# A change to a kernel

A Trainium2 kernel in raw Bass. Each change is traced through the code before it is run; then its result is given, and at the end why.

## The inputs

From the reference program:

~~~python
D_MODEL = 1024
BATCH = 1
SEQ = 256
DEPTH = 1
D_MIX = D_MODEL
D_POOL = D_MIX // 2
D_ATTN = D_MIX - D_POOL
POOL_WINDOWS = (2, 4, 8, 16)
N_POOL_GROUPS = len(POOL_WINDOWS)
POOL_GROUP_DIM = D_POOL // N_POOL_GROUPS
HEAD_DIM = 64
N_HEADS = D_ATTN // HEAD_DIM
DILATION_PAIRS = ((128, 1), (512, 4), (2048, 16))
Q_BLOCK = 128
D_PROJ_IN = D_POOL + 3 * D_ATTN
D_FF = 2816
N_MOD = 9
EPS = 1e-6
DEPTH_2 = 2
N_MIXERS = 2
N_HEADS_2 = D_MODEL // HEAD_DIM
MIX_WIDTH = N_HEADS_2 * HEAD_DIM
N_KV_A = max(1, N_HEADS_2 // 8)
N_KV_B = max(1, N_HEADS_2 // 4)
WINDOW = 128
MOBA_BLOCK = 256
MOBA_TOPK = 3
MOBA_Q_CHUNK = 16
ROPE_THETA = 10000.0
NORM_EPS = 1e-5
NEG = -1e30
N_LAYERS_A = (DEPTH_2 + 1) // 2
N_LAYERS_B = DEPTH_2 // 2
IN_A = 2 * MIX_WIDTH + 2 * N_KV_A * HEAD_DIM
IN_B = 2 * MIX_WIDTH + 2 * N_KV_B * HEAD_DIM
_drawn_inputs = setup_inputs
def setup_inputs(seed=0):
    out = dict(first_inputs(seed))
    for name, value in second_inputs(seed + 1).items():
        if name != "x":
            out[name + "_2"] = value
    return out
def setup_inputs(seed=0):
    import zlib
    import numpy as np
    out = dict(_drawn_inputs(seed))
    spreads = {}
    factors = {'b_ada': 2.69,
     'g_ffn1': 7.367,
     'g_mix': 4.872,
     'pool_scale': 5.284,
     'g_ffn2': 7.279,
     'norm_g_2': 8.0,
     'sinks_a_2': 5.317,
     'final_g_2': 2.943}
    for name, (base, spread) in spreads.items():
        noise = np.random.default_rng([zlib.crc32(name.encode()), seed]).standard_normal(out[name].shape)
        drawn = base * np.exp(spread * noise) if base else spread * noise
        out[name] = jnp.asarray(drawn.astype(out[name].dtype))
    for name, factor in factors.items():
        out[name] = (out[name] * factor).astype(out[name].dtype)
    return out
~~~

## The kernel

This version passes the check below. Parts that the changes do not touch are left out, as marked.

~~~python
from contextlib import ExitStack
import numpy as np
import concourse.bass as bass
from concourse import mybir
F32 = mybir.dt.float32
F32R = mybir.dt.float32r
ALU = mybir.AluOpType
ACT = mybir.ActivationFunctionType
AX_X = mybir.AxisListType.X
P = 128
S = 256
D = 1024
DC = D // P
F = 2816
UC = 256
UNIT = DC * UC
FB = F // UC
# ... lines 18 to 21 left out
SCALE = HD ** -0.5
MOD_UNITS = 9 * D // UC
MOD_START = 2 * D // UC
SW = 384
C_IDENT, C_ROT, C_DIST, C_MULT, C_WIN, C_CAUSAL = 0, 128, 256, 640, 1024, 1408
# ... lines 27 to 49 left out
        out[:, C_COUNT + 16 * g:C_COUNT + 16 * (g + 1)] = w / np.minimum(np.arange(16) + 1, w)
    return out
# ... lines 52 to 65 stand in the diff
            for i in range(1, 4):
                order += [f"Q{i}", f"TPV{i - 1}", "ROTQ", f"Z{i}", f"SC{i}"]
            order += ["OUTA", "TPV3", "OUTB", "OUT1", "OUT2", "OUT3"]
        for what in order:
# ... lines 70 to 72 left out
            if kind in ("U", "K", "V", "KV", "Q", "Z", "W"):
                st.update(job=True, p=p, first=p == first_job)
# ... lines 75 to 82 left out
                    u += 1
            elif kind in ("ROTK", "ROTQ"):
# ... lines 85 to 92 stand in the diff
                y += 2
            elif kind in ("OUTA", "OUTB", "OUT"):
                st["u"] = u
                st["first_y"] = first_y
                if kind != "OUTA":
# ... lines 98 to 101 left out
        for st, after in zip(steps, steps[1:]):
            st["next"] = after
        if name == "pool":
            u += 3 * FB
        plans[name] = steps
# ... lines 107 to 112 stand in the diff
def build(nc, x, c, w_ada, b_ada, g_ffn1, w1_gate, w1_up, w1_down, g_mix, w_in, w_pool, pool_scale, w_out,
          g_ffn2, w2_gate, w2_up, w2_down, g_final, norm_g_2, w_in_a_2, sinks_a_2, w_in_b_2, w_out_2,
          final_g_2, shape_consts, out):
    with ExitStack() as ctx:
        def sb(name, shape, dt=F32):
            return ctx.enter_context(nc.sbuf_tensor(name, shape, dt))
        def sem(name):
            return ctx.enter_context(nc.semaphore(name))
# ... lines 121 to 123 left out
        ada = sb("ada", [P, 2, DC, UC])
        macc = sb("macc", [P, 2, UC])
# ... lines 126 to 150 left out
        ones = sb("ones", [P, P])
# ... lines 152 to 155 left out
        cT = sb("cT", [P, DC])
# ... lines 157 to 170 left out
        acc = [ctx.enter_context(nc.psum_tensor(f"acc{i}", [P, 512], F32)) for i in range(4)]
        sc = [ctx.enter_context(nc.psum_tensor(f"sc{i}", [P, 512], F32)) for i in range(2)]
        tp0 = ctx.enter_context(nc.psum_tensor("tp0", [P, 512], F32))
        stat = ctx.enter_context(nc.psum_tensor("stat", [P, 512], F32))
# ... lines 175 to 178 left out
        mod0_ps, mod1_ps, mod2_ps = sc[1][:, 0:16], stat[:, S:S + 4], sc[0][:, 0:4]
        rope_c, rope_s = tn[:, 0:2], tn[:, 2:4]
        rowsA = kd[0:72, 0, 0:P]
        rowsB = kd[0:60, 1, 0:P]
# ... lines 183 to 190 left out
        c_mul = cT[:, :].unsqueeze(2).to_broadcast([P, DC, UC])
# ... lines 192 to 199 left out
        rows_in = sem("rows_in")
        x_in = sem("x_in")
        ada0_in = [sem(f"ada0_in{s}") for s in range(5)]
        ada_in = [sem(f"ada_in{s}") for s in range(2)]
        set_done = sem("set_done")
        rows_t = sem("rows_t")
        gains_done = sem("gains_done")
# ... lines 207 to 212 stand in the diff
        res_done = sem("res_done")
        sq_done = sem("sq_done")
# ... lines 215 to 233 left out
        sm_read = sem("sm_read")
# ... lines 235 to 259 left out
        w_ada_v = by_chunk(w_ada[0])
# ... lines 261 to 271 left out
        def head_place(mixer, local):
            kv = {"pool": local // 2, "window": local // 8, "causal": local // 4}[mixer]
            v = {"pool": local, "window": local // 8, "causal": local // 4}[mixer]
            return local % 2, kv, HD * v
        @block.sync
        def _(sp):
            def load_unit(u, view, add=0, reps=None):
                if u >= NS or reps is not None:
# ... lines 280 to 330 stand in the diff
                            continue
                        n = st["i"] if st["kind"] != "OUTB" else 0
                        if st["kind"] in ("OUTB", "OUT"):
                            load_unit(st["u"], out_w[name][:, :, n * UC:(n + 1) * UC])
                        else:
# ... lines 336 to 342 stand in the diff
                    sp.dma_start(sinks[:, :], sinks_a_2.to_broadcast([P, 16])).then_inc(late_in, 16)
            for j in range(4):
                sp.wait_ge(res_out, j + 1)
                sp.dma_start(out[0].rearrange("(b p) n -> p b n", p=P)[:, :, j * UC:(j + 1) * UC],
                             xo[:, :, j * UC:(j + 1) * UC]).then_inc(out_sent, 16)
            sp.wait_ge(out_sent, 64)
        @block.gpsimd
        def _(pool):
            steps = [0]
            def link(ins):
                steps[0] += 1
# ... lines 354 to 371 stand in the diff
                slope = 2.0 ** (-8.0 * (h + 1) / 8)
                link(nc.gpsimd.tensor_scalar(alibi[:, h % 2], consts[:, C_DIST:C_DIST + SW], -slope, None, ALU.mult))
                nc.gpsimd.tensor_tensor(alibi[:, h % 2], alibi[:, h % 2], consts[:, C_MULT:C_MULT + SW],
                                        ALU.add).then_inc(alibi_done, 1)
            def pooling(g):
                src = tmp[:, g]
                own = tmp[:, g, 8:8 + S]
                for i in range(g + 1):
                    to = pw[:, i % 2]
                    link(nc.gpsimd.tensor_tensor(to[:, 8:8 + S], src[:, 8:8 + S], src[:, 8 - 2 ** i:8 - 2 ** i + S],
                                                 ALU.add))
                    src = to
                win = src[:, 8:8 + S]
                link(nc.gpsimd.tensor_scalar(win, win, 1.0 / 2 ** (g + 1), None, ALU.mult))
                link(nc.gpsimd.tensor_tensor(win[:, 0:16], win[:, 0:16],
                                             consts[:, C_COUNT + 16 * g:C_COUNT + 16 * (g + 1)], ALU.mult))
                ins = nc.gpsimd.tensor_tensor(own, win, own, ALU.subtract)
                ins.then_inc(pooled, 1)
                pool.wait_ge(pooled, g + 1)
            pool.wait_ge(tables_in, 16)
            bias(0)
            bias(1)
            pool.wait_ge(hlo_done, FB)
            link(nc.gpsimd.memset(tmp[:, :, 0:8], 0.0))
            for st in PLANS["pool"]:
                if st["kind"] == "U":
                    pool.wait_ge(job_out, st["p"] + 1)
                    pooling(2 * st["i"])
                    pooling(2 * st["i"] + 1)
# ... lines 401 to 410 stand in the diff
                if u >= UNITS:
                    return
                n = 16 * (u // NS + 1)
                act.wait_ge(landed[u % NS], n + 16 * reps if reps is not None else n)
                nc.scalar.activation(whi[:, u % NS], raw[:, u % NS], ACT.Copy).then_inc(hi_done, 1)
# ... lines 416 to 423 left out
            def deviation(k):
                act.wait_ge(ss_done, DC * (k + 1))
                eps = tiny[:, 0:1] if k <= 3 else tiny[:, 1:2]
                nc.scalar.activation(std[:, :], ss_ps, ACT.Sqrt, bias=eps, scale=1.0 / D).then_inc(std_done, 1)
            def norm_high(k):
                for m in range(DC):
# ... lines 430 to 435 stand in the diff
                pair = bank[:, :].rearrange("p (b n) -> p b n", b=2)
                kind, i, mixer = st["kind"], st["i"], st["mixer"]
                if kind == "U":
                    ins = nc.scalar.activation(tmp[:, 2 * i:2 * i + 2, 8:8 + S], pair, ACT.Copy)
                elif kind == "K":
                    to = kd[:, 2 * i:2 * i + 2] if mixer == "pool" else kraw[:, :, :]
                    ins = nc.scalar.activation(to, pair, ACT.Copy)
                elif kind == "V":
                    ins = nc.scalar.activation(vv[:, :, UC * i:UC * (i + 1)], pair, ACT.Copy)
                elif kind == "KV":
# ... lines 446 to 448 left out
                elif kind == "Q":
                    ins = nc.scalar.activation(qT[:, :, :] if mixer == "pool" else qraw[:, :, :], pair, ACT.Copy,
                                               scale=SCALE)
# ... lines 452 to 455 left out
                else:
                    if i:
                        act.wait_ge(ylo_done, st["y"])
                    for n in range(2):
                        ch = 48 + 2 * i + n
# ... lines 461 to 464 left out
                if kind == "W":
                    act.wait_ge(job_out, st["p"] + 1)
                    nc.scalar.activation(yhi[:, 2 * i:2 * i + 2], kraw[:, :, :], ACT.Copy).then_inc(yhi_done, 1)
                else:
                    high(st["u"] + NS)
            def duplicate(st):
                act.wait_ge(rope_done, st["r"] + 1)
                for half in range(2):
                    for src in range(2):
                        if st["mixer"] == "window":
                            to, of = kd[64 * half:64 * half + 64, src], kraw[64 * src:64 * src + 64, 0]
                        else:
                            to, of = kd[64 * half:64 * half + 64, src::2], kraw[64 * src:64 * src + 64, :]
# ... lines 478 to 491 left out
            def probabilities(st, n):
                h = st["h"] + n
                act.wait_ge(tp_done, h + 1)
                nc.scalar.activation(probT[:, h % 2], tp[h % 2][:, 0:SW], ACT.Copy).then_inc(pt_done, 1)
            def outputs(st, early):
# ... lines 497 to 499 left out
                for n in range(2):
# ... lines 501 to 503 left out
                    nc.scalar.activation(yhi[:, y_chunk(st, n)], og[:, g % 2], ACT.Copy).then_inc(yhi_done, 1)
            def mixer(name):
                before = None
                for st in PLANS[name]:
# ... lines 508 to 523 left out
                    elif st["kind"] in ("OUTB", "OUT"):
# ... lines 525 to 527 left out
                        else:
                            k = MIX_NORM[name] + 1
                            act.wait_ge(delta, DC * RESIDUAL[k] + 2 * j + 2)
                            if j == 0:
# ... lines 532 to 537 stand in the diff
                done = (FB * 3 - 1) * f
                def silu(i, reps=None):
                    add = reps if reps is not None else 0
                    if n0 + i > 0:
                        act.wait_ge(hid_done, n0 + i + add)
                    nc.scalar.activation(silu_g, sc[0][:, :].rearrange("p (b n) -> p b n", b=2),
                                         ACT.Silu).then_inc(silu_done, 1)
                def hidden_high(i, reps=None):
                    act.wait_ge(hid_done, n0 + i + 1 + (reps if reps is not None else 0))
                    nc.scalar.activation(hhi[:, :, :], hidden, ACT.Copy).then_inc(hhi_done, 1)
# ... lines 548 to 553 left out
                with act.Fori(0, FB - 1) as j:
                    u = base + 2
# ... lines 556 to 561 left out
                    hidden_high(1, reps=j)
                    high(u + 5, reps=j)
# ... lines 564 to 580 stand in the diff
            high(2)
            ffn(0)
# ... lines 583 to 605 left out
            nc.scalar.activation(fst[:, 1], fst[:, 0], ACT.Sqrt, bias=tiny[:, 1:2], scale=1.0 / D).then_inc(fstd_done, 1)
        @block.vector
        def _(dve):
# ... lines 609 to 613 left out
            def low(u, reps=None):
                if u >= UNITS:
                    return
                dve.wait_ge(hi_done, u + 1 + (3 * reps if reps is not None else 0))
                nc.vector.tensor_tensor(wlo[:, u % NS], raw[:, u % NS], whi[:, u % NS].bitcast(F32),
                                        ALU.subtract).then_inc(lo_done, 1)
            def residual(k, chunks=range(DC)):
                for m in chunks:
# ... lines 622 to 626 left out
                    else:
                        gate = mod[:, 40 + m:41 + m] if k == 2 else gate_h[:, k // 2, m:m + 1]
# ... lines 629 to 631 left out
            def normalise(k):
                dve.wait_ge(std_done, k + 1)
                link(nc.vector.reciprocal(rstd[:, :], std[:, :]))
                for m in range(DC + 1):
                    if m < DC:
                        if k == 3:
                            nc.vector.scalar_tensor_tensor(out=hT[:, m], in0=hT[:, m], scalar=norm_gain(k, m),
                                                           in1=rstd[:, :], op0=ALU.mult,
                                                           op1=ALU.mult).then_inc(res_done, 1)
# ... lines 641 to 643 left out
                        nc.vector.scalar_tensor_tensor(out=tn[:, m % 4], in0=hT[:, m], scalar=norm_gain(k, m),
                                                       in1=rstd[:, :], op0=ALU.mult, op1=ALU.mult).then_inc(t_done, 1)
                    if m > 0 and k != 3:
                        n = m - 1
                        dve.wait_ge(nhi_done, DC * tnum[k] + n + 1)
                        nc.vector.scalar_tensor_tensor(out=nlo[:, n], in0=tn[:, n % 4], scalar=norm_shift(k, n),
# ... lines 650 to 666 stand in the diff
                return nc.vector.scalar_tensor_tensor(
                    out=coefA[:, k], in0=mod[:, 24 * k + 8:24 * k + 16], scalar=1.0,
                    in1=gainT[:, gain_col[k]:gain_col[k] + 8], op0=ALU.add, op1=ALU.mult)
            def job(st):
# ... lines 671 to 675 left out
                elif st["kind"] == "Q" and st["next"]["kind"] in ("TPV", "ROTK") or st["kind"] == "Z":
# ... lines 677 to 679 left out
            def rope(st):
# ... lines 681 to 684 left out
                if one:
                    src, ps = kraw[:, 0], rot_ps[:, 0:S]
                    a, b, to, co, si = rope_c[:, 0], rope_s[:, 0], kraw[:, 0], cos1, sin1
                else:
                    src = kraw[:, :, :] if st["kind"] == "ROTK" else qraw[:, :, :]
                    ps = rot_ps[:, :].rearrange("p (b n) -> p b n", b=2)
                    a, b, co, si = rope_c, rope_s, cos2, sin2
                    to = kraw[:, :, :] if st["kind"] == "ROTK" else qT[:, :, :]
                nc.vector.tensor_tensor(a, src, co, ALU.mult).then_inc(dve_step, 1)
# ... lines 694 to 696 left out
                nc.vector.tensor_tensor(to, a, b, ALU.add).then_inc(rope_done, 1)
            def masked_max(st, n):
# ... lines 699 to 704 left out
                else:
                    at = C_WIN if st["mixer"] == "window" else C_CAUSAL
# ... lines 707 to 711 left out
                ins.then_inc(sm_read, 1)
                dve.wait_ge(sm_read, h + 1)
                if st["mixer"] == "window":
                    head = st["local"] + n
                    nc.vector.tensor_scalar(nm[:, s], mx[:, s], sinks[:, head:head + 1], -1.0, ALU.max,
                                            ALU.mult).then_inc(nm_done, 1)
                else:
                    nc.vector.tensor_scalar(nm[:, s], mx[:, s], -1.0, None, ALU.mult).then_inc(nm_done, 1)
# ... lines 720 to 730 left out
            def outputs(st):
                for n in range(2):
# ... lines 733 to 742 left out
                    ch = y_chunk(st, n)
# ... lines 744 to 746 left out
            def mixer(name):
                before, query = None, None
                for st in PLANS[name]:
# ... lines 750 to 771 left out
                    elif kind == "TPV":
# ... lines 773 to 775 left out
                    elif kind in ("OUTB", "OUT"):
                        if name != "causal":
                            residual(MIX_NORM[name] + 1, range(2 * st["i"], 2 * st["i"] + 2))
# ... lines 779 to 784 stand in the diff
            def gate(st):
                dve.wait_ge(job_out, st["p"] + 1)
                pair = acc[st["p"] % 2][:, :].rearrange("p (b n) -> p b n", b=2)
                nc.vector.scalar_tensor_tensor(out=sz[:, :, :], in0=sz[:, :, :], scalar=1.0, in1=pair, op0=ALU.add,
                                               op1=ALU.mult).then_inc(z_done, 1)
            def ffn(f):
                base, n0 = FFN_UNIT[f], FB * f
                done = (FB * 3 - 1) * f
                up_ps = sc[1][:, :].rearrange("p (b n) -> p b n", b=2)
                def hidden_product(i, reps=None):
                    add = reps if reps is not None else 0
                    dve.wait_ge(silu_done, n0 + i + 1 + add)
                    if n0 + i > 0:
                        dve.wait_ge(hlo_done, n0 + i + add)
                    nc.vector.tensor_tensor(hidden, silu_g, up_ps, ALU.mult).then_inc(hid_done, 1)
                def hidden_low(i, reps=None):
                    dve.wait_ge(hhi_done, n0 + i + 1 + (reps if reps is not None else 0))
                    nc.vector.tensor_tensor(hlo[:, :, :], hidden, hhi[:, :, :].bitcast(F32),
                                            ALU.subtract).then_inc(hlo_done, 1)
                low(base + 3)
                dve.wait_ge(ffn_used, done + 2)
# ... lines 806 to 813 stand in the diff
                    dve.wait_ge(ffn_used, 3 * j + (done + 4))
                    hidden_product(1, reps=j)
                    low(u + 4, reps=j)
# ... lines 817 to 831 stand in the diff
                low(base + 3 * FB + 2)
            nc.vector.memset(tiny[:, 0:1], EPS1)
# ... lines 834 to 837 left out
            nc.vector.tensor_copy(gainT[:, :], sc[0][:, 128:188]).then_inc(gains_done, 1)
            dve.wait_ge(c_done, 1)
# ... lines 840 to 845 stand in the diff
            link(coefficient(0))
# ... lines 847 to 853 left out
            dve.wait_ge(mod_done, 32)
# ... lines 855 to 864 left out
            nc.vector.tensor_reduce(fst[:, 0], fss[:, :, :], AX_X, ALU.add).then_inc(fsum_done, 1)
# ... lines 866 to 874 left out
        def _(pe):
            mm = nc.tensor.matmul
            def split_product(to, stat_hi, stat_lo, mov_hi, mov_lo, first, last):
                mm(to, stat_hi, mov_hi, start=first, stop=False, skip_group_check=True)
                mm(to, stat_hi, mov_lo, start=False, stop=False, skip_group_check=True)
                return mm(to, stat_lo, mov_hi, start=False, stop=last, skip_group_check=True)
            def sum_squares(k, m):
# ... lines 882 to 890 stand in the diff
                hi, lo = rows8(whi, slot), rows8(wlo, slot)
                order = [(m, ch) for m in chunks for ch in range(DC)]
                if k is not None:
                    order = [(m, ch) for ch in range(DC) for m in chunks]
                for m, ch in order:
                    if k is not None and m == 0:
                        pe.wait_ge(nlo_done, DC * tnum[k] + ch + 1)
                    at = slice(m * P, (m + 1) * P)
                    ins = split_product(bank[:, m * S:(m + 1) * S], hi[:, ch, at], lo[:, ch, at],
                                        nhi[:, ch], nlo[:, ch], ch == 0 and (k is None or m == 0), ch == DC - 1)
                return ins
            def project_rows(bank, slot, col, width, at0):
                hi, lo = rows8(whi, slot), rows8(wlo, slot)
                for b in range(2):
                    for ch in range(DC):
                        tok = slice(b * P, (b + 1) * P)
                        to = bank[:, at0 + b * width:at0 + (b + 1) * width]
# ... lines 908 to 948 left out
            def rotate(st):
# ... lines 950 to 954 left out
                if st["kind"] == "ROTK" and st["mixer"] == "window":
                    mm(rot_ps[:, 0:S], rotation, kraw[:, 0], start=True, stop=True).then_inc(rot_done, 1)
                else:
                    src = kraw if st["kind"] == "ROTK" else qraw
                    mm(rot_ps[:, :], rotation, src[:, :, :].rearrange("p b n -> p (b n)"), start=True,
                       stop=True).then_inc(rot_done, 1)
# ... lines 961 to 967 stand in the diff
                for n in heads:
                    h = st["h"] + n
                    half, kv, _ = head_place(st["mixer"], st["local"] + n)
                    if h >= 2:
                        pe.wait_ge(sm_read, h - 1)
                    part = slice(64 * half, 64 * half + 64)
                    mm(sc[h % 2][:, 0:P], qT[part, n // 2, 0:P], kd[part, kv, 0:P], start=True, stop=True)
                    mm(sc[h % 2][:, P:SW], qT[part, n // 2, P:S], kd[part, kv, :], start=True,
# ... lines 976 to 984 left out
            def values(st, n):
                h, g = st["h"] + n, st["g"] + n // 2
                half, _, col = head_place(st["mixer"], st["local"] + n)
# ... lines 988 to 991 left out
                to = o_ps[n // 2]
# ... lines 993 to 1008 left out
            def y_ready(st, ch):
                pe.wait_ge(ylo_done, st["first_y"] + (ch // 2 + 1 if ch < 4 else ch - 1)
                           if st["mixer"] == "pool" else st["first_y"] + ch + 1)
            def out_product(st, j, m, chunks, first, last):
                hi, lo = rows8(whi, st["u"] % NS), rows8(wlo, st["u"] % NS)
                at = slice(m * P, (m + 1) * P)
# ... lines 1015 to 1020 left out
            def out_rows(st, j, b, chunks, last):
                hi, lo = rows8(whi, st["u"] % NS), rows8(wlo, st["u"] % NS)
                tok = slice(b * P, (b + 1) * P)
                to = acc[j][:, b * S:(b + 1) * S]
# ... lines 1025 to 1032 left out
            def residual_rows(j):
                for b in range(2):
                    for n in range(2):
                        at = b * S + n * P
# ... lines 1037 to 1079 left out
            def mixer(name):
                before = None
                for st in PLANS[name]:
# ... lines 1083 to 1085 left out
                    elif kind in ("ROTK", "ROTQ"):
                        rotate(st)
                    elif kind == "SC":
                        scores(st, (2, 3) if before["kind"] == "Z" else range(4))
                    elif kind == "TPV":
                        attend(st, before["kind"] == "Q")
# ... lines 1092 to 1097 stand in the diff
            def ffn(f):
                base, n0, k = FFN_UNIT[f], FB * f, FFN_NORM[f]
                def gate(u, i, reps=None, norm=None):
                    add = reps if reps is not None else 0
                    pe.wait_ge(lo_done, u + 1 + 3 * add)
                    if n0 + i > 0:
                        pe.wait_ge(silu_done, n0 + i + add)
                    project(sc[0], u % NS, norm).then_inc(ffn_used, 1)
                def up(u, i, reps=None):
                    add = reps if reps is not None else 0
                    pe.wait_ge(lo_done, u + 1 + 3 * add)
                    if n0 + i > 0:
                        pe.wait_ge(hid_done, n0 + i + add)
                    project(sc[1], u % NS).then_inc(ffn_used, 1)
                def down(u, i, reps=None):
                    add = reps if reps is not None else 0
                    hi, lo = rows2(whi, u % NS), rows2(wlo, u % NS)
                    pe.wait_ge(lo_done, u + 1 + 3 * add)
                    pe.wait_ge(hlo_done, n0 + i + 1 + add)
                    for m in range(DC):
                        for n in range(2):
                            at = slice(m * P, (m + 1) * P)
                            ins = split_product(acc[m // 2][:, (m % 2) * S:(m % 2 + 1) * S], hi[:, n, at], lo[:, n, at],
                                                hhi[:, n], hlo[:, n], False, False)
                        yield m, ins
                gate(base, 0, norm=k)
# ... lines 1124 to 1129 stand in the diff
                    for m, ins in down(base + 4, 0, reps=j):
# ... lines 1131 to 1143 stand in the diff
                sum_squares(k + 1, DC - 2)
                sum_squares(k + 1, DC - 1)
            pe.wait_ge(consts_in, 16)
            pe.wait_ge(rows_in, 128)
            nc.tensor.transpose(sc[0][:, 0:72], rowsA, ident[0:72, 0:72]).then_inc(rows_t, 1)
            nc.tensor.transpose(sc[0][:, 128:188], rowsB, ident[0:60, 0:60]).then_inc(rows_t, 1)
            pe.wait_ge(x_in, 16)
            for m in range(DC):
                for b in range(2):
                    at = (m % 2) * S + b * P
# ... lines 1154 to 1168 stand in the diff
            pe.wait_ge(tables_in, 16)
            mixer("pool")
# ... lines 1171 to 1186 left out
        for st in PLANS[name]:
# ... lines 1188 to 1210 left out
~~~

## The check

Each version is built for the chip and then run in the instruction-level simulator with its race detector on. The run must end, and the outputs must be finite and agree with the reference within bounds. A version can fail by a data race, a semaphore race, a deadlock, NaN or inf, wrong values, a read of memory that it has not written, or a refusal by the build. The simulator fills memory that was never written with NaN and refuses most reads of bytes that still belong to an earlier tile.

## Change 1, to the kernel above

~~~diff
--- before.py
+++ after.py
@@ -52,14 +52,16 @@
 MIX_NORM = {"pool": 1, "window": 4, "causal": 5}
 def mixer_plan():
     u, p, r, h, g, y, z = 3 * FB, 0, 0, 0, 0, 0, 0
+    mods = MOD_START
     plans = {}
     for name in ("pool", "window", "causal"):
         steps = []
         first_job, first_head, first_pair, first_y, first_rot = p, h, g, y, r
         if name == "pool":
-            order = ["U0", "U1", "MOD28", "K0", "K1", "V0", "V1", "Q0", "SC0",
-                     "W0", "W1", "MAC30", "MAC31", "Q1", "TPV0", "SC1",
-                     "OUTA", "TPV1", "OUTB", "MOD30", "MAC32", "MAC33", "OUT1", "OUT2", "MOD32", "OUT3"]
+            order = ["U0", "U1", "K0", "MAC20", "K1", "V0", "MOD20", "V1", "MAC22", "Q0", "SC0",
+                     "W0", "W1", "MOD22", "MAC24", "Q1", "TPV0", "SC1",
+                     "OUTA", "TPV1", "OUTB", "MOD24", "MAC26", "OUT1", "MOD26", "MAC28", "OUT2",
+                     "MOD28", "MAC30", "OUT3", "MOD30"]
         else:
             order = ["KV0", "Q0"] if name == "window" else ["K0", "V0", "Q0"]
             order += ["ROTK", "ROTQ", "Z0", "SC0"]
@@ -85,8 +87,11 @@
                 st.update(r=r, p=p - 1 if kind == "ROTQ" else first_job)
                 r += 1
             elif kind == "SC":
-                st.update(h=h, local=h - first_head, rots=r)
+                st.update(h=h, local=h - first_head, rots=r, mods=mods)
                 h += 4
+            elif kind == "MOD":
+                st["h"] = h
+                mods = i + 2
             elif kind == "TPV":
                 st.update(h=first_head + 4 * i, g=g, y=y, local=4 * i)
                 g += 2
@@ -107,6 +112,15 @@
     assert u == 3 * FB + 12 + 3 * FB + 13 + 14
     return plans, u
 PLANS, UNITS = mixer_plan()
+ADA_SLOT = {a: 1 if 9 <= a < 20 else a % 2 for a in range(MOD_START, MOD_UNITS)}
+def ada_landings(a):
+    return 16 * sum(ADA_SLOT[n] == ADA_SLOT[a] for n in range(MOD_START, a + 1))
+def by_act(a):
+    return a % 3 != 2 if a < MOD_START else 20 <= a < 32 and a % 2 == 1
+def products(a, act):
+    return sum(by_act(n) == act for n in range(a + 1))
+def slot_before(a):
+    return max([n for n in range(MOD_START, a) if ADA_SLOT[n] == ADA_SLOT[a]], default=-1) + 1
 FFN_UNIT = (0, 3 * FB + 12)
 FFN_NORM = (0, 2)
 RESIDUAL = {1: 0, 2: 1, 3: 2, 5: 3}
@@ -207,6 +221,7 @@
         c_done = sem("c_done")
         x_t = sem("x_t")
         prod_done = sem("prod_done")
+        aprod_done = sem("aprod_done")
         macc_done = sem("macc_done")
         mod_cols = sem("mod_cols")
         mod_done = sem("mod_done")
@@ -280,51 +295,62 @@
                     sp.wait_ge(lo_done, u - NS + 1 + (3 * reps if reps is not None else 0))
                 sp.dma_start(raw[:, u % NS, :].rearrange("p (c n) -> p c n", c=view.shape[1]),
                              view).then_inc(landed[u % NS], 16)
-            def load_ada(a, col, reps=None):
-                if a >= 10 or reps is not None:
-                    sp.wait_ge(macc_done, a - 9 + (2 * reps if reps is not None else 0))
-                sp.dma_start(ada[:, a % 2], w_ada_v[:, :, bass.ds(col, UC)]).then_inc(ada_in[a % 2], 16)
+            def load_ada(a, reps=None):
+                col = a * UC if reps is None else reps * UC + a * UC
+                if slot_before(a):
+                    sp.wait_ge(macc_done, slot_before(a) + (reps if reps is not None else 0))
+                sp.dma_start(ada[:, ADA_SLOT[a]], w_ada_v[:, :, bass.ds(col, UC)]).then_inc(ada_in[ADA_SLOT[a]], 16)
+            sp.dma_start(rowsB[52:60, :], c.rearrange("a (k p) -> (a k) p", p=P)).then_inc(rows_in, 16)
+            sp.dma_start(rowsB[0:8, :], g_ffn1.rearrange("a (k p) -> (a k) p", p=P)).then_inc(rows_in, 16)
             sp.dma_start(consts[:, 0:P], shape_consts[:, 0:P]).then_inc(consts_in, 16)
             sp.dma_start(rowsA, b_ada.rearrange("a (k p) -> (a k) p", p=P)).then_inc(rows_in, 16)
             sp.dma_start(xo[:, :, :], x[0].rearrange("(b p) n -> p b n", p=P)).then_inc(x_in, 16)
             for a in range(MOD_START):
                 if a >= 5:
-                    sp.wait_ge(mod_cols, a - 4)
+                    sp.wait_ge(macc_done, a - 4)
                 sp.dma_start(start_slots[a % 5], w_ada_v[:, :, a * UC:(a + 1) * UC]).then_inc(ada0_in[a % 5], 16)
-                if a == 5:
-                    sp.wait_ge(mod_cols, 4)
+                if a == 6:
+                    sp.wait_ge(macc_done, 4)
                     load_unit(0, ffn_w[0][0][:, :, 0:UC])
-            sp.wait_ge(mod_cols, 5)
+            sp.wait_ge(macc_done, 5)
             load_unit(1, ffn_w[0][1][:, :, 0:UC])
-            sp.wait_ge(mod_cols, MOD_START)
+            sp.wait_ge(macc_done, 6)
+            load_ada(8)
+            sp.wait_ge(macc_done, MOD_START)
             for f in range(2):
                 base = FFN_UNIT[f]
                 gate, up, down = ffn_w[f]
                 if f == 1:
                     load_unit(base, gate[:, :, 0:UC])
                     load_unit(base + 1, up[:, :, 0:UC])
+                    load_ada(32)
+                    load_ada(33)
                 first = f == 0
                 if first:
                     sp.dma_start(rows8(raw, 2), gate[:, :, UC:2 * UC]).then_inc(landed[2], 16)
+                    load_ada(9)
                     load_unit(3, up[:, :, UC:2 * UC])
                     load_unit(4, down[:, 0:2, :])
-                    load_ada(8, 8 * UC)
-                    load_ada(9, 9 * UC)
                     sp.dma_start(consts[:, P:C_END], shape_consts[:, P:C_END]).then_inc(tables_in, 16)
-                with sp.Fori(1 if first else 0, FB - 1) as j:
-                    u = base + 2
-                    load_unit(u, gate[:, :, bass.ds(j * UC + UC, UC)], reps=j)
-                    load_unit(u + 1, up[:, :, bass.ds(j * UC + UC, UC)], reps=j)
-                    load_unit(u + 2, down[:, bass.ds(j * 2, 2), :], reps=j)
-                    if first:
-                        load_ada(8, j * 2 * UC + 8 * UC, reps=j)
-                        load_ada(9, j * 2 * UC + 9 * UC, reps=j)
+                for start, end in ((1, FB - 1),) if first else ((0, 2), (2, FB - 1)):
+                    with sp.Fori(start, end) as j:
+                        u = base + 2
+                        load_unit(u, gate[:, :, bass.ds(j * UC + UC, UC)], reps=j)
+                        load_unit(u + 1, up[:, :, bass.ds(j * UC + UC, UC)], reps=j)
+                        load_unit(u + 2, down[:, bass.ds(j * 2, 2), :], reps=j)
+                        if first:
+                            load_ada(10, reps=j - 1)
+                    if end == 2:
+                        load_ada(34)
+                        load_ada(35)
+                if first:
+                    load_ada(19)
                 load_unit(base + 32, down[:, 2 * (FB - 1):2 * FB, :])
                 if first:
-                    load_ada(28, 28 * UC)
-                    load_ada(29, 29 * UC)
+                    load_ada(20)
                     sp.dma_start(wpool[:, :, :], w_pool[0].rearrange("g c d -> c g d")).then_inc(wpool_in, 16)
-                    ada_after = {3 * FB + 2: (30, 31), 3 * FB + 9: (32, 33), 3 * FB + 11: (34, 35)}
+                    ada_after = {3 * FB + 1: (21,), 3 * FB + 5: (22, 23), 3 * FB + 8: (24, 25), 3 * FB + 9: (26, 27),
+                                 3 * FB + 10: (28, 29), 3 * FB + 11: (30, 31)}
                 for name in ("pool",) if first else ("window", "causal"):
                     for st in PLANS[name]:
                         if "u" not in st or st["kind"] == "OUTA":
@@ -336,7 +362,7 @@
                             at = first_col[name][st["kind"]] + n * UC
                             load_unit(st["u"], in_w[name][:, :, at:at + UC])
                         for a in ada_after.get(st["u"], ()):
-                            load_ada(a, a * UC)
+                            load_ada(a)
                 if first:
                     sp.dma_start(fgain[:, :], final_g_2.rearrange("(a n) -> a n", a=1).to_broadcast([P, D])
                                  ).then_inc(late_in, 16)
@@ -354,18 +380,23 @@
                 ins.then_inc(pool_step, 1)
                 pool.wait_ge(pool_step, steps[0])
             def product(a, reps=None):
-                n = 16 * ((a - MOD_START) // 2 + 1)
-                pool.wait_ge(ada_in[a % 2], n + 16 * reps if reps is not None else n)
-                nc.gpsimd.tensor_tensor(ada[:, a % 2], ada[:, a % 2], c_mul, ALU.mult).then_inc(prod_done, 1)
+                to = ada[:, ADA_SLOT[a]]
+                pool.wait_ge(ada_in[ADA_SLOT[a]], ada_landings(a) + (16 * reps if reps is not None else 0))
+                nc.gpsimd.tensor_tensor(to, to, c_mul, ALU.mult).then_inc(prod_done, 1)
             nc.gpsimd.memset(ones[:, :], 1.0).then_inc(set_done, 1)
             nc.gpsimd.memset(zero_r[:, :].bitcast(F32), 0.0).then_inc(set_done, 1)
             nc.gpsimd.memset(pw[:, :, :], 0.0).then_inc(set_done, 1)
             pool.wait_ge(c_done, 1)
+            for a in range(MOD_START):
+                if not by_act(a):
+                    pool.wait_ge(ada0_in[a % 5], 16 * (a // 5 + 1))
+                    nc.gpsimd.tensor_tensor(start_slots[a % 5], start_slots[a % 5], c_mul,
+                                            ALU.mult).then_inc(prod_done, 1)
             product(8)
             product(9)
             with pool.Fori(0, FB - 1) as j:
                 product(10, reps=j)
-                product(11, reps=j)
+            product(20)
             def bias(h):
                 if h >= 2:
                     pool.wait_ge(sm_read, h - 1)
@@ -401,10 +432,10 @@
                 elif st["kind"] == "SC":
                     for h in range(max(2, 4 * st["i"]), 4 * st["i"] + 4):
                         bias(h)
-                elif st["kind"] == "MAC":
+                elif st["kind"] == "MAC" and st["i"] > 20:
                     product(st["i"])
-            product(34)
-            product(35)
+            for a in range(32, MOD_UNITS):
+                product(a)
         @block.scalar
         def _(act):
             def high(u, reps=None, by=None):
@@ -430,6 +461,16 @@
                     act.wait_ge(t_done, DC * tnum[k] + m + 1)
                     nc.scalar.activation(nhi[:, m], tn[:, m % 4], ACT.Identity,
                                          bias=norm_shift(k, m)).then_inc(nhi_done, 1)
+            def product(a):
+                if a < MOD_START:
+                    to = start_slots[a % 5]
+                    act.wait_ge(ada0_in[a % 5], 16 * (a // 5 + 1))
+                else:
+                    to = ada[:, ADA_SLOT[a]]
+                    act.wait_ge(ada_in[ADA_SLOT[a]], ada_landings(a))
+                for ch in range(DC):
+                    ins = nc.scalar.activation(to[:, ch], to[:, ch], ACT.Copy, scale=cT[:, ch:ch + 1])
+                ins.then_inc(aprod_done, 1)
             def job(st):
                 act.wait_ge(job_done, st["p"] + 1)
                 bank = acc[st["p"] % 2]
@@ -532,6 +573,8 @@
                                 load_sqrt(k)
                             squares(k, range(2 * j, 2 * j + 2))
                         high(st["u"] + NS)
+                    elif st["kind"] == "MAC":
+                        product(st["i"] + 1)
                     before = st
             def ffn(f):
                 base, n0 = FFN_UNIT[f], FB * f
@@ -564,17 +607,23 @@
                 load_sqrt(FFN_NORM[f] + 1)
                 squares(FFN_NORM[f] + 1)
                 high(base + 3 * FB + 2)
-            act.dma_start(rowsB[52:60, :], c.rearrange("a (k p) -> (a k) p", p=P)).then_inc(rows_in, 16)
-            for at, g in ((0, g_ffn1), (8, g_mix), (16, g_ffn2), (32, norm_g_2), (48, pool_scale)):
+            for at, g in ((8, g_mix), (16, g_ffn2), (32, norm_g_2), (48, pool_scale)):
                 rows = g.rearrange("a (k p) -> (a k) p", p=P)
                 act.dma_start(rowsB[at:at + rows.shape[0], :], rows).then_inc(rows_in, 16)
             act.dma_start(rowsB[24:32, :], g_final.rearrange("(k p) -> k p", p=P)).then_inc(rows_in, 16)
             act.wait_ge(gains_done, 2)
             nc.scalar.activation(cT[:, :], gainT[:, 52:60], ACT.Silu).then_inc(c_done, 1)
             act.wait_ge(set_done, 4)
+            act.wait_ge(c_done, 1)
             load_sqrt(0)
+            product(0)
+            product(1)
             squares(0)
+            product(3)
             deviation(0)
+            product(4)
+            product(6)
+            product(7)
             high(0)
             norm_high(0)
             high(1)
@@ -650,17 +699,20 @@
                                                        in1=nhi[:, n].bitcast(F32), op0=ALU.add,
                                                        op1=ALU.subtract).then_inc(nlo_done, 1)
             def reduce_products(a, reps=None):
-                n = a - MOD_START + 1
-                dve.wait_ge(prod_done, n + (2 * reps if reps is not None else 0))
-                dve.wait_ge(mod_cols, a - 1 + (2 * reps if reps is not None else 0))
-                nc.vector.tensor_reduce(macc[:, a % 2], ada[:, a % 2].rearrange("p c n -> p n c"), AX_X,
+                add = reps if reps is not None else 0
+                dve.wait_ge(aprod_done if by_act(a) else prod_done, products(a, by_act(a)) + add)
+                slot = a % 2 if a < MOD_START else ADA_SLOT[a]
+                last = max([n for n in range(a) if (n % 2 if n < MOD_START else ADA_SLOT[n]) == slot], default=-1)
+                if last >= 0:
+                    dve.wait_ge(mod_cols, last + 1 + add)
+                src = start_slots[a % 5] if a < MOD_START else ada[:, slot]
+                nc.vector.tensor_reduce(macc[:, slot], src.rearrange("p c n -> p n c"), AX_X,
                                         ALU.add).then_inc(macc_done, 1)
             def mod_out(a, count=2, reps=None):
                 n = 2 * count
-                add = 2 * reps if reps is not None else 0
-                dve.wait_ge(mod_cols, a + count + add)
-                ps = mod0_ps if a == 0 else mod2_ps if 28 <= a < 34 else mod1_ps
-                at = 2 * a if reps is None else reps * 4 + 2 * a
+                dve.wait_ge(mod_cols, a + count + (reps if reps is not None else 0))
+                ps = mod0_ps if a == 0 else (mod2_ps if 20 <= a < 32 or a == 34 else mod1_ps)[:, 0:n]
+                at = 2 * a if reps is None else reps * 2 + 2 * a
                 nc.vector.tensor_tensor(mod[:, bass.ds(at, n)], ps, biasT[:, bass.ds(at, n)],
                                         ALU.add).then_inc(mod_done, count)
             def coefficient(k):
@@ -779,6 +831,7 @@
                         low(st["u"] + NS)
                     elif kind == "MAC":
                         reduce_products(st["i"])
+                        reduce_products(st["i"] + 1)
                     elif kind == "MOD":
                         mod_out(st["i"])
                     before = st
@@ -806,8 +859,14 @@
                 hidden_product(0)
                 low(base + 4)
                 hidden_low(0)
-                reduce_products(34 if f else 8)
-                reduce_products(35 if f else 9)
+                if f == 0:
+                    reduce_products(8)
+                    reduce_products(9)
+                    mod_out(8, 1)
+                else:
+                    reduce_products(32)
+                    reduce_products(33)
+                    mod_out(32)
                 with dve.Fori(0, FB - 1) as j:
                     u = base + 2
                     low(u + 3, reps=j)
@@ -817,15 +876,17 @@
                     hidden_low(1, reps=j)
                     low(u + 5, reps=j)
                     if f == 0:
-                        mod_out(8, reps=j)
+                        mod_out(9, 1, reps=j)
                         reduce_products(10, reps=j)
-                        reduce_products(11, reps=j)
                 if f == 1:
+                    reduce_products(34)
+                    reduce_products(35)
                     mod_out(34)
                     dve.wait_ge(mod_done, MOD_UNITS)
                     link(nc.vector.tensor_scalar(gate_h[:, 1], mod[:, 64:72], 0.5, None, ALU.mult))
                 else:
-                    dve.wait_ge(mod_done, 28)
+                    mod_out(19, 1)
+                    dve.wait_ge(mod_done, 20)
                     nc.vector.tensor_scalar(gate_h[:, 0], mod[:, 16:24], 0.5, None, ALU.mult)
                     link(coefficient(1))
                 residual(FFN_NORM[f] + 1)
@@ -840,6 +901,8 @@
             for m in range(DC):
                 dve.wait_ge(x_t, 2 * (m // 2) + 2)
                 nc.vector.tensor_copy(hT[:, m], acc[m // 2][:, (m % 2) * S:(m % 2 + 1) * S]).then_inc(res_done, 1)
+            for a in range(MOD_START):
+                reduce_products(a)
             low(0)
             mod_out(0, MOD_START)
             dve.wait_ge(mod_done, MOD_START)
@@ -882,9 +945,10 @@
                 pe.wait_ge(sq_done, DC * k + m + 1)
                 mm(ss_ps, ones[:, :], sq[:, m % 4], start=(m == 0), stop=(m == DC - 1)).then_inc(ss_done, 1)
             def mod_sum(a, to, reps=None):
-                pe.wait_ge(macc_done, a - MOD_START + 1 + (2 * reps if reps is not None else 0))
+                pe.wait_ge(macc_done, a + 1 + (reps if reps is not None else 0))
+                slot = a % 2 if a < MOD_START else ADA_SLOT[a]
                 for n in range(2):
-                    ins = mm(to[:, n:n + 1], macc[:, a % 2, n * P:(n + 1) * P], ones[:, 0:1],
+                    ins = mm(to[:, n:n + 1], macc[:, slot, n * P:(n + 1) * P], ones[:, 0:1],
                              start=True, stop=True)
                 ins.then_inc(mod_cols, 1)
             def project(bank, slot, k=None, chunks=(0, 1)):
@@ -961,7 +1025,7 @@
             def scores(st, heads):
                 if st["mixer"] == "pool":
                     pe.wait_ge(job_out, st["jobs"])
-                    pe.wait_ge(mod_done, 30)
+                    pe.wait_ge(mod_done, st["mods"])
                 else:
                     pe.wait_ge(rope_done, st["rots"])
                     pe.wait_ge(kd_done, 1 if st["mixer"] == "window" else 2)
@@ -1092,6 +1156,8 @@
                     elif kind in ("OUTA", "OUTB", "OUT"):
                         out_step(st)
                     elif kind == "MOD":
+                        if st["h"]:
+                            pe.wait_ge(sm_read, st["h"])
                         mod_sum(st["i"], mod2_ps[:, 0:2])
                         mod_sum(st["i"] + 1, mod2_ps[:, 2:4])
                     before = st
@@ -1124,6 +1190,11 @@
                 up(base + 1, 0)
                 for bank in acc:
                     mm(bank[:, :], zero_r[:, 0:P], zero_r[:, :], start=True, stop=False, skip_group_check=True)
+                if f == 0:
+                    mod_sum(8, mod1_ps[:, 0:2])
+                else:
+                    mod_sum(32, mod1_ps[:, 0:2])
+                    mod_sum(33, mod1_ps[:, 2:4])
                 with pe.Fori(0, FB - 1) as j:
                     gate(base + 2, 1, reps=j)
                     up(base + 3, 1, reps=j)
@@ -1131,13 +1202,16 @@
                         if m == DC - 1:
                             ins.then_inc(ffn_used, 1)
                     if f == 0:
-                        mod_sum(8, mod1_ps[:, 0:2], reps=j)
-                        mod_sum(9, mod1_ps[:, 2:4], reps=j)
-                if f == 1:
-                    mod_sum(34, mod1_ps[:, 0:2])
-                    mod_sum(35, mod1_ps[:, 2:4])
+                        pe.wait_ge(mod_done, 9 + j)
+                        mod_sum(9, mod1_ps[:, 0:2], reps=j)
+                if f == 0:
+                    pe.wait_ge(mod_done, 19)
+                    mod_sum(19, mod1_ps[:, 0:2])
                 for m, ins in down(base + 32, FB - 1):
                     ins.then_inc(delta, 1)
+                    if f == 1 and m == 1:
+                        mod_sum(34, mod2_ps[:, 0:2])
+                        mod_sum(35, mod2_ps[:, 2:4])
                     if m >= 3 and m % 2:
                         sum_squares(k + 1, m - 3)
                         sum_squares(k + 1, m - 2)
@@ -1154,15 +1228,9 @@
                     ins = nc.tensor.transpose(acc[m // 2][:, at:at + P], xo[:, b, m * P:(m + 1) * P], ident)
                 ins.then_inc(x_t, 1)
             pe.wait_ge(set_done, 4)
-            pe.wait_ge(c_done, 1)
             for a in range(MOD_START):
-                pe.wait_ge(ada0_in[a % 5], 16 * (a // 5 + 1))
-                for n in range(2):
-                    for ch in range(DC):
-                        ins = mm(mod0_ps[:, 2 * a + n:2 * a + n + 1], start_slots[a % 5][:, ch, n * P:(n + 1) * P],
-                                 cT[:, ch:ch + 1], start=(ch == 0), stop=(ch == DC - 1))
-                ins.then_inc(mod_cols, 1)
-                if a == 3:
+                mod_sum(a, mod0_ps[:, 2 * a:2 * a + 2])
+                if a == 1:
                     for m in range(DC):
                         sum_squares(0, m)
             ffn(0)
~~~

### Trace

1. The diff, hunk by hunk.
- Plan: the pool order gets MAC20..MAC30 and MOD20..MOD30; SC carries `mods`, MOD carries `h`.
- Helpers: `ADA_SLOT`, `ada_landings`, `by_act`, `products`, `slot_before`; new semaphore `aprod_done`.
- Sync queue: loads of c and g_ffn1 move here; `load_ada` waits `macc_done` per slot; new `ada_after`.
- Pool engine: start products 2 and 5, one product per FFN trip, product(20), even units in MAC, then 32..35.
- ACT: `product` with `scale=cT` on start units and on odd units 21..31.
- DVE: `reduce_products` for all units, `mod_out` with counts, two reductions per MAC, `gate_h` wait 20.
- PE: the start matmuls give way to `mod_sum` through `macc`; MOD waits `sm_read`; FFN sums are regrouped; units 34 and 35 go to the sc[0] bank.

2. Rows. Does `pe.wait_ge(rows_in, 128)` still hold? Sync gives c, g_ffn1 and rowsA, 3 loads; ACT gives four in the loop plus g_final, 5. That is 8 * 16 = 128.

3. Start units 0..7. ACT takes 0, 1, 3, 4, 6, 7; Pool takes 2 and 5. DVE reduces in order: unit 2 waits `products(2, False)` = 1 and `mod_cols` 1; unit 3 waits `aprod_done` 3. Could PE's `sum_squares` after a == 1 jam this? It needs ACT's `squares(0)`, issued after product(0) and product(1), and DVE has already copied hT. ACT's product(6) needs the second landing in slot 1, loaded after `macc_done` 2; product(7) needs a load behind `macc_done` 4, that is units 0..3, whose products ACT and Pool issue earlier. No cycle. cT is read after `act.wait_ge(c_done, 1)`. The definition of `start_slots` is left out, so its aliasing with raw and ada is not judged.

4. First FFN. Slot 1 carries 9..19. Trip j of the sync loop runs `load_ada(10, reps=j - 1)`: j = 1 loads unit 10 after `macc_done` 10; j = 5 loads 14 after 14; j = 9 loads 18 after 18. Pool waits 32 + 16j on slot 1: j = 0 is the second landing (9, 10), j = 9 the eleventh (19). DVE's reduction of 10+j waits `prod_done` 5+j and `mod_cols` 10+j. PE's sum 9+j waits `mod_done` 9+j: 8 + 1 at j = 0, 18 at j = 9. The last sum, unit 19, waits 19; DVE then reaches 20 and waits for it. Counts agree.

5. Stat bank. Can `mod_sum(19)`, with `start=True`, clear a running `ss_ps` group, or can DVE's read meet PE's sums? `mod_sum(19)` precedes the first `sum_squares(k + 1, ...)`. That sum needs squares of a residual which DVE issues only after `dve.wait_ge(mod_done, 20)`. It closes. In f == 1, units 34 and 35 go to sc[0], whose last reader, silu, precedes the `hlo_done` that `down` waited for. The Trainium skill's PSUM page says that a first matmul clears bits over the whole bank in the quadrants it writes, so the choice of sc[0] there is sound.

6. Value of NS. The FFN loops keep `u % NS` fixed while units advance by 3 per trip, and `landed` rises 16 per trip, so NS = 3. The load of unit u waits `lo_done` u-2.

7. Unit numbers in the pool mixer. 3 * FB = 33 and the mixer has 12 units (assert). U, K, V, Q take eight: U0 33, U1 34, K0 35, K1 36, V0 37, V1 38, Q0 39, Q1 40. The out steps take OUTB 41, OUT1 42, OUT2 43, OUT3 44. `ada_after` therefore issues 21 behind 34; 22, 23 behind 38; 24, 25 behind 41; 26, 27 behind 42; 28, 29 behind 43; 30, 31 behind 44.

8. Does an ada wait hold up a weight load that an earlier step needs? `high(st["u"] + NS)` makes each step convert the unit three later.
- 22 and 23 wait `macc_done` 21 and 22, from MAC20. They stand before load 39, needed by `high(39)` at K1. MAC20 precedes K1: closes.
- 24 and 25 wait 23 and 24, from MAC22. They stand before load 42, needed at Q0. MAC22 precedes Q0: closes.
- 26 and 27 wait 25 and 26, from MAC24. They stand before load 43, needed at TPV0, the step after Q1. MAC24 precedes Q1: closes.
- 28 and 29: `slot_before(28)` = 27 and `slot_before(29)` = 28, so reductions 26 and 27 are needed, from MAC26. They stand before load 44. The step with u + 3 = 44 is OUTB, and the order reads "OUTB", "MOD24", "MAC26", "OUT1". OUTB comes before MAC26.

9. Is the need at OUTB real? On DVE the branch `elif kind in ("OUTB", "OUT")` ends with `low(st["u"] + NS)` at branch level, so OUTB runs `low(44)`, which waits `hi_done` 45. Only ACT's `high(44)`, at the end of ACT's own OUTB branch, supplies that. It waits `landed[2]` at 16 * (44 // 3 + 1) = 240. Units 2, 5, ..., 41 give 14 landings, 224; the fifteenth is unit 44.

10. Can unit 44 land otherwise? Its only load is the OUT3 step of the sync loop, behind `load_ada(28)` with `sp.wait_ge(macc_done, 27)`. The 27th increment is DVE's `reduce_products(26)` at MAC26, behind DVE's own `low(44)`. The cycle is sync waiting on DVE, DVE on ACT, ACT on sync. `load_ada(29)` adds a second one, since unit 27's product is ACT's at MAC26, behind `high(44)`. In the old plan the pair behind 42 waited only for reductions 30 and 31, done before Q1, and the last pair stood behind 44, so this cycle is new.

11. Remaining place: 30 and 31 wait 29 and 30, from MAC28, and stand before load 45, needed by `high(45)` at OUT1, which precedes MAC28. That is a second cycle of the same form. MOD's `sm_read` wait comes after scores already issued, and scores wait `mods` values already summed; nothing further there.

12. Weighing: start, FFN 0 and the mixer up to OUTB keep their counts. At OUTB the three queues wait on each other on every schedule, with no dependence on timing. Aliasing behind left-out lines is a lesser risk. The forecast is a hang in the pool mixer at OUTB.

Verdict before the run: it deadlocks (chance of passing: 4 in 100).

### Result

The version deadlocked.

~~~text
DeadlockException: Deadlock detected!
simulate(): machine quiescent with 37 timeline(s) still parked — deadlock:
  core 0 I-1698: parked on SemWait { wait: SyncWait { sync_type: semaphore, id: 103, ant_name: Some("hi_done"), wait_mode: sem_ge_imm, wait_value: Some(45), wait_reg: None }, receive_overhead_ns: 7 }
  core 0 I-169: parked on SemWait { wait: SyncWait { sync_type: semaphore, id: 126, ant_name: Some("macc_done"), wait_mode: sem_ge_imm, wait_value: Some(27), wait_reg: None }, receive_overhead_ns: 0 }
  core 0 I-3588: parked on SemWait { wait: SyncWait { sync_type: semaphore, id: 126, ant_name: Some("macc_done"), wait_mode: sem_ge_imm, wait_value: Some(27), wait_reg: None }, receive_overhead_ns: 29 }
  core 0 I-439: parked on SemWait { wait: SyncWait { sync_type: semaphore, id: 117, ant_name: Some("ada_in0"), wait_mode: sem_ge_imm, wait_value: Some(96), wait_reg: None }, receive_overhead_ns: 35 }
[cut]
~~~

## Trying a fix

Steps 8 to 11 found this: `hi_done` 45 is unit 44's conversion, `macc_done` 27 is `load_ada(28)`, and `ada_in0` 96 is unit 28's landing. Loads 28, 29 belong behind weight load 44, and 30, 31 behind load 45, or 46, which OUT2 converts before MAC30.

~~~diff
--- before.py
+++ after.py
@@ -324,4 +324,6 @@
                     load_unit(base, gate[:, :, 0:UC])
                     load_unit(base + 1, up[:, :, 0:UC])
+                    load_ada(30)
+                    load_ada(31)
                     load_ada(32)
                     load_ada(33)
@@ -351,5 +353,5 @@
                     sp.dma_start(wpool[:, :, :], w_pool[0].rearrange("g c d -> c g d")).then_inc(wpool_in, 16)
                     ada_after = {3 * FB + 1: (21,), 3 * FB + 5: (22, 23), 3 * FB + 8: (24, 25), 3 * FB + 9: (26, 27),
-                                 3 * FB + 10: (28, 29), 3 * FB + 11: (30, 31)}
+                                 3 * FB + 11: (28, 29)}
                 for name in ("pool",) if first else ("window", "causal"):
                     for st in PLANS[name]:
~~~

OUTB gets weight 44 before the wait on MAC26; OUT1 and OUT2 get 45 and 46 before the waits on MAC28. Loads 32 and 33 then need only MAC30, ahead of OUT3's conversion of 47. Slot order and landing counts stay as they were. The remaining risk is a fault after OUTB that the deadlock hid, such as a bank or buffer conflict in the second FFN behind left-out lines. Chance of passing: 84 in 100.

The patched version passed the check.

The pass confirms that moving these loads behind 44 and 46 cures the deadlock, and shows no later fault that the check can find; the patched version was not run on a chip. Every product, sum and wait of the change stays. It gives up issuing units 28 to 31 earlier in the weight stream. The two moves were not tested apart. The other place to mend is the `order` list, where the MAC steps could stand earlier.

## Why change 1 failed

The rule comes from the code: a queue blocked on a wait issues nothing behind it, so a guarded load may stand only where its guard rises without the loads behind it. Before the change, the last pair stood behind unit 44 and needed only MAC32 and MAC33, which precede OUT1. A chip would hang too: the Trainium skill's page on debugging hangs names unsatisfiable semaphore waits as a cause (not run).

The trace in hindsight. The forecast was right, by the true cause. Steps 8 to 10 decided it. Step 11's second cycle also recounts: 30 and 31 wait 29 and 30, ahead of unit 45, which `high(45)` at OUT1 needs before MAC28. The failing run never reached it; the patched version lacks it, because both loads now stand behind units 45 and 46. The results support step 7's unit numbers, which rest partly on left-out lines. Step 3's doubt about the aliasing of `start_slots` is not settled by the deadlock, though the patched version met the same check without touching those lines.

To carry over. When a change interleaves new guarded loads with a weight stream on one in-order queue, find for each guard the step that raises it. Neither that step nor anything it waits for, work ahead of it on its own queue included, may need a load standing behind the guard. Here the weight conversions and the reductions share in-order queues, so the reduction that raises the guard must come before the conversion of the next weight load.
